# A change to a kernel

A Trainium2 kernel in raw Bass. Each change is traced through the code before it is run; then its result is given, and at the end why.

## The inputs

From the reference program:

~~~python
D_MODEL = 1024
BATCH = 1
SEQ = 1024
DEPTH = 1
HEAD_DIM = 128
ATTN_GROUPS = ((128, 1), (512, 4), (2048, 16))
N_GROUPS = 3
HEADS_PER_GROUP = 4
ATTN_QKV_W = N_GROUPS * HEADS_PER_GROUP * HEAD_DIM
ATTN_OUT = HEADS_PER_GROUP * HEAD_DIM
CONV_CH = 512
CONV_WIDTH = 31
N_MEM = 256
N_XHEADS = 4
XATTN_W = N_XHEADS * HEAD_DIM
N_BRANCH = 3
D_FF = 2816
FFN_CONV_WIDTH = 3
N_BUCKETS = 32
MAX_DISTANCE = 2048
N_REL_HEADS = N_GROUPS * HEADS_PER_GROUP
RMS_EPS = 1e-6
LN_EPS = 1e-5
N_IN = 3 * ATTN_QKV_W + 2 * CONV_CH + XATTN_W + N_BRANCH * D_MODEL
IN_SPLITS = (ATTN_QKV_W, 2 * ATTN_QKV_W, 3 * ATTN_QKV_W,
             3 * ATTN_QKV_W + CONV_CH, 3 * ATTN_QKV_W + 2 * CONV_CH,
             3 * ATTN_QKV_W + 2 * CONV_CH + XATTN_W)
kernel_name = "hybrid_gated_dilated_conformer_block"
_drawn_inputs = setup_inputs
def setup_inputs(seed: int = 0) -> dict:
    key = jax.random.key(seed)
    ks = iter(jax.random.split(key, 32))
    nrm = lambda shape, scale: scale * jax.random.normal(next(ks), shape, jnp.float32)
    L = DEPTH
    return {
        "x": nrm((BATCH, SEQ, D_MODEL), 1.0),
        "mem": nrm((BATCH, N_MEM, D_MODEL), 1.0),
        "rel_bias_table": nrm((N_BUCKETS, N_REL_HEADS), 0.2),
        "attn_norm_w": 1.0 + nrm((L, D_MODEL), 0.02),
        "w_in": nrm((L, D_MODEL, N_IN), D_MODEL ** -0.5),
        "b_gate": nrm((L, N_BRANCH * D_MODEL), 0.02),
        "q_norm_w": 1.0 + nrm((L, N_GROUPS, HEAD_DIM), 0.02),
        "k_norm_w": 1.0 + nrm((L, N_GROUPS, HEAD_DIM), 0.02),
        "w_attn_o": nrm((L, ATTN_OUT, D_MODEL), ATTN_OUT ** -0.5),
        "conv_dw_w": nrm((L, CONV_WIDTH, CONV_CH), CONV_WIDTH ** -0.5),
        "conv_dw_b": nrm((L, CONV_CH), 0.02),
        "conv_ln_w": 1.0 + nrm((L, CONV_CH), 0.02),
        "conv_ln_b": nrm((L, CONV_CH), 0.02),
        "w_conv_o": nrm((L, CONV_CH, D_MODEL), CONV_CH ** -0.5),
        "mem_norm_w": 1.0 + nrm((L, D_MODEL), 0.02),
        "w_mem_kv": nrm((L, D_MODEL, 2 * XATTN_W), D_MODEL ** -0.5),
        "xq_norm_w": 1.0 + nrm((L, HEAD_DIM), 0.02),
        "xk_norm_w": 1.0 + nrm((L, HEAD_DIM), 0.02),
        "w_cross_o": nrm((L, XATTN_W, D_MODEL), XATTN_W ** -0.5),
        "w_out": nrm((L, D_MODEL, D_MODEL), D_MODEL ** -0.5),
        "ffn_norm_w": 1.0 + nrm((L, D_MODEL), 0.02),
        "w_up": nrm((L, D_MODEL, 2 * D_FF), D_MODEL ** -0.5),
        "ffn_conv_w": nrm((L, FFN_CONV_WIDTH, 2 * D_FF), FFN_CONV_WIDTH ** -0.5),
        "ffn_conv_b": nrm((L, 2 * D_FF), 0.02),
        "w_down": nrm((L, D_FF, D_MODEL), D_FF ** -0.5),
    }
def setup_inputs(seed=0):
    import zlib
    import numpy as np
    out = dict(_drawn_inputs(seed))
    spreads = {}
    factors = {'rel_bias_table': 4.21,
     'attn_norm_w': 6.904,
     'b_gate': 8.0,
     'q_norm_w': 8.0,
     'k_norm_w': 8.0,
     'conv_dw_b': 22.068,
     'conv_ln_w': 33.485,
     'conv_ln_b': 35.491,
     'mem_norm_w': 8.0,
     'xq_norm_w': 8.0,
     'xk_norm_w': 8.0,
     'ffn_norm_w': 15.25,
     'ffn_conv_b': 15.006}
    for name, (base, spread) in spreads.items():
        noise = np.random.default_rng([zlib.crc32(name.encode()), seed]).standard_normal(out[name].shape)
        drawn = base * np.exp(spread * noise) if base else spread * noise
        out[name] = __import__('jax').numpy.asarray(drawn.astype(out[name].dtype))
    for name, factor in factors.items():
        out[name] = (out[name] * factor).astype(out[name].dtype)
    return out
~~~

## The kernel

This version passes the check below. Parts that the changes do not touch are left out, as marked.

~~~python
import math
from contextlib import ExitStack
import numpy as np
import concourse.bass as bass
from concourse import mybir
F32 = mybir.dt.float32
F32R = mybir.dt.float32r
ALU = mybir.AluOpType
ACT = mybir.ActivationFunctionType
AX = mybir.AxisListType
P = 128
S = 1024
D = 1024
NT = S // P
KT = D // P
CW = 512
HD = 128
NH = 4
NG = 3
# ... lines 20 to 22 left out
CONV_W = 31
CONV_CH = 512
FT = CONV_CH // P
N_MEM = 256
MT = N_MEM // P
# ... lines 28 to 34 left out
RING = 8
# ... lines 36 to 38 left out
V_FFN_NORM = V_MEM_NORM + KT
# ... lines 40 to 50 left out
V_DW = V_FW + 3 * 2 * NU
# ... lines 52 to 54 left out
NVECS = NV + NG + 1
# ... lines 56 to 85 left out
def build(nc, x, mem, rel_bias_table, attn_norm_w, w_in, b_gate, q_norm_w, k_norm_w, w_attn_o, conv_dw_w,
# ... lines 87 to 93 left out
    with ctx:
# ... lines 95 to 99 left out
        whi = at("whi", RING * slot_bytes, [RING, CW], F32R)
        wlo = at("wlo", 2 * RING * slot_bytes, [RING, CW], F32R)
# ... lines 102 to 104 left out
        SMALL = ACTS + 2 * KT * S * 4
        ident = at("ident", SMALL, [P])
        mirror_sb = at("mirror_sb", SMALL + 512, [P])
        vecs = at("vecs", SMALL + 1024, [NVECS])
# ... lines 109 to 120 left out
        psum = ctx.enter_context(nc.psum_tensor("psum", [P, 8, CW], F32))
# ... lines 122 to 136 left out
        def split_hi(act, turn, pos):
# ... lines 138 to 140 left out
            nc.scalar.copy(whi[:, pos, :], stage[:, pos, :]).then_inc(w_hi, 1)
        def split_lo(dve, turn, pos):
            dve.wait_ge(w_hi, RING * turn + pos + 1)
            nc.vector.tensor_tensor(wlo[:, pos, :], stage[:, pos, :], whi[:, pos, :].bitcast(F32),
                              ALU.subtract).then_inc(w_lo[pos % 2], 1)
        def wait_slot(pe, turn, pos):
            pe.wait_ge(w_lo[pos % 2], 4 * turn + pos // 2 + 1)
        def splits_act(act, turn, first=0, end=RING):
            for pos in range(first, end):
                split_hi(act, turn, pos)
        def splits_dve(dve, turn, first=0, end=RING):
            for pos in range(first, end):
# ... lines 153 to 158 left out
        for g in range(NG):
# ... lines 160 to 170 left out
            sources.append([piece(w_out, k, j * CW) for k in range(KT)])
        def load_turns(sp, first, last):
            for turn in range(first, last):
                for pos in range(RING):
                    load_slot(sp, turn, pos, sources[turn][pos])
        def three(pe, dst, lhs, rhs, first, last):
            nc.tensor.matmul(dst, lhs[1], rhs[0], start=first, stop=False, skip_group_check=True)
            nc.tensor.matmul(dst, lhs[0], rhs[1], start=False, stop=False, skip_group_check=True)
# ... lines 179 to 191 stand in the diff
                    mm.then_inc(gemm_done, 1)
                if between:
                    between(k)
        def wait_gemm(eng, index):
            if index < 2 * MT:
                chunk, last = index // MT, index % MT == MT - 1
            else:
                chunk, last = 2 + (index - 2 * MT) // NT, (index - 2 * MT) % NT == NT - 1
            if chunk < BASE_GLU // RING:
                turn = chunk
            elif chunk == BASE_GLU // RING:
# ... lines 203 to 227 left out
        class Rows:
            def __init__(self, before, rows, junk, tiles, batch, wcol, hi, lo, stat=0, banks=lambda b: (4, 5, 6, 7)):
                self.rows, self.junk, self.tiles, self.batch, self.wcol = rows, junk, tiles, batch, wcol
                self.hi, self.lo, self.stat, self.banks = hi, lo, stat, banks
                self.tile0 = before.tile0 + before.tiles if before else 0
                self.batch0 = before.batch0 + before.tiles // before.batch if before else 0
                self.bank0 = before.bank0 + before.tiles // before.batch * KT if before else 0
# ... lines 235 to 251 left out
        def rows_dve_scale(dve, r, b):
            dve.wait_ge(row_rstd, r.batch0 + b + 1)
            for t in range(b * r.batch, (b + 1) * r.batch):
                nc.vector.tensor_scalar(r.rows[:, t, :], r.rows[:, t, :], row_scale[:, r.stat + t:r.stat + t + 1],
                                        None, ALU.mult).then_inc(row_scaled, 1)
        def rows_pe_bank(pe, r, b, k):
# ... lines 258 to 260 left out
            if r.bank(b, k) < 2:
                pe.wait_ge(gemm_freed, io + 2 * NT)
            for i in range(r.batch):
                mm = nc.tensor.transpose(psum[:, r.bank(b, k), i * P:(i + 1) * P],
                                         r.rows[:, b * r.batch + i, k * P:(k + 1) * P], ident[:])
            mm.then_inc(row_tr, 1)
# ... lines 267 to 272 left out
        def rows_act_hi(act, r, b, which=range(KT)):
            for n, w, src, hi, _ in rows_parts(r, b, which):
                act.wait_ge(row_tr, n + 1)
                nc.scalar.activation(hi, src, ACT.Copy, scale=w).then_inc(row_hi, 1)
        def rows_dve_lo(dve, r, b, which=range(KT)):
            for n, w, src, hi, lo in rows_parts(r, b, which):
                dve.wait_ge(row_hi, n + 1)
                nc.vector.scalar_tensor_tensor(lo, src, w, hi.bitcast(F32), ALU.mult,
                                               ALU.subtract).then_inc(row_lo, 1)
# ... lines 282 to 319 left out
        param_loads.append((q_norm_w[0], rows_a[row:row + NG, :]))
        param_loads.append((k_norm_w[0], rows_a[row + NG:row + 2 * NG, :]))
        row += 2 * NG
# ... lines 323 to 334 left out
        hn_sq = sem("hn_sq")
# ... lines 336 to 338 left out
        hn_tr = sem("hn_tr")
        hn_hi = sem("hn_hi")
        hn_lo = sem("hn_lo")
# ... lines 342 to 351 left out
        o_read = sem("o_read")
        o_stored = [sem("o_stored_even"), sem("o_stored_odd")]
        bias_loaded = sem("bias_loaded")
        bias_flipped = sem("bias_flipped")
        bias_ready = sem("bias_ready")
        v_hi_done = sem("v_hi_done")
        kv_loaded = sem("kv_loaded")
        b_hi = sem("b_hi")
        b_lo = sem("b_lo")
        def norm_act_square(act, n, index, sq):
# ... lines 362 to 368 stand in the diff
                                    ALU.add).then_inc(hn_ss, 1)
        def norm_pool(pool, n):
            pool.wait_ge(hn_ss, n + 1)
            nc.gpsimd.tensor_scalar(meansq[:, 0:NH], sumsq[:, 0:NH], 1.0 / HD, RMS_EPS, ALU.mult,
                                    ALU.add).then_inc(hn_ms, 1)
            pool.wait_ge(hn_ms, n + 1)
            nc.gpsimd.tensor_tensor(rstd[:, n % 2, 0:NH], meansq[:, 0:NH], minus_half[:, 0:NH],
                                    ALU.pow).then_inc(hn_rstd, 1)
        def norm_dve_scale(dve, n, index, qn):
            dve.wait_ge(hn_rstd, n + 1)
# ... lines 379 to 385 stand in the diff
            pe.wait_ge(gemm_freed, index + 1)
# ... lines 387 to 410 stand in the diff
            return a[:, :, t * P:(t + 1) * P]
        def memory_stage():
            def sync(sp):
                sp.dma_start(mem_rows[:], mem.rearrange("(t p) d -> p t d", p=P)).then_inc(mem_loaded, 16)
                sp.dma_start(ident[:], identity).then_inc(ident_loaded, 16)
                for src, dst in param_loads:
                    sp.dma_start(dst, src).then_inc(params_loaded, 16)
                load_turns(sp, 0, 1)
# ... lines 419 to 426 left out
                sp.wait_ge(lines_copied, NG)
                sp.dma_start(bias_lines.rearrange("g h i -> h g i"), lines_sb[0:NH, :, :]).then_inc(lines_stored, 16)
            def scalar(act):
                rows_act_squares(act, mr, range(MT), lambda e, t: e.wait_ge(mem_loaded, 16))
# ... lines 431 to 439 left out
                for k in range(KT):
                    if k == 4:
                        values_hi(act, 0, MT, new_kv[2][:, 0, :])
# ... lines 443 to 448 left out
                values_hi(act, 1, MT + 1, new_kv[2][:, 1, :])
# ... lines 450 to 456 left out
            def vector(dve):
# ... lines 458 to 461 left out
                nc.vector.tensor_copy(vecs[:, 0:NV], psum[:, 0, 0:NV]).then_inc(vecs_ready, 1)
                dve.wait_ge(vecs_ready, 1)
                nc.vector.tensor_scalar(vecs[:, V_QS:V_QS + NG], vecs[:, V_QNORM:V_QNORM + NG], HD ** -0.5, None,
                                        ALU.mult).then_inc(vecs_ready, 1)
                nc.vector.tensor_scalar(vecs[:, V_QS + NG:V_QS + NG + 1], vecs[:, V_XQ:V_XQ + 1], HD ** -0.5, None,
                                        ALU.mult).then_inc(vecs_ready, 1)
# ... lines 468 to 490 left out
            def tensor(pe):
                pe.wait_ge(ident_loaded, 16)
                pe.wait_ge(row_scaled, MT)
# ... lines 494 to 499 left out
                for f in range(FT):
                    tr = nc.tensor.transpose(psum[:, 0, V_DW + f * CONV_W:V_DW + (f + 1) * CONV_W],
                                             dw_rows[0:CONV_W, f * P:(f + 1) * P], ident[0:CONV_W, 0:CONV_W])
                tr.then_inc(params_tr, 1)
# ... lines 504 to 539 left out
        sq = at("sq", off, [CW])
        qn = at("qn", off + 2048, [CW])
# ... lines 542 to 560 left out
        for turn in range(BASE_ATT // RING, BASE_ATT // RING + 3 * NG):
# ... lines 562 to 576 left out
        def w_sums_dve(dve, n, which):
# ... lines 578 to 581 left out
            for j in which:
# ... lines 583 to 585 left out
                nc.vector.tensor_tensor(dst, a, b, ALU.subtract).then_inc(t_sum, 1)
        class Tile:
            def __init__(self, kind, g, t, i):
                self.kind, self.g, self.t = kind, g, t
                self.index = 2 * MT + i
                self.turn = BASE_CROSS // RING if kind == "X" else BASE_ATT // RING + i // NT
                self.n = MT + 2 * NT * g + (NT if kind == "Q" else 0) + t
                self.v = MT + NT * g + t
                self.a = NT * g + t
                self.prev = kind == "Q" and (t > 0 if g == 0 else t % 2 == 1 if g == 1 else False)
                self.width = 2 * P if self.prev or kind == "X" else P
                self.qcol = V_QS + g
# ... lines 598 to 604 stand in the diff
        tiles = []
        for g in range(NG):
            for kind in "KVQ":
                tiles += [Tile(kind, g, t, len(tiles) + t) for t in range(NT)]
        tiles += [Tile("X", NG, t, len(tiles) + t) for t in range(NT)]
        N_TILES = len(tiles)
        NARROW = [tl.a for tl in tiles if tl.narrow]
        assert tiles[NT - 1].index == 2 * MT + NT - 1
        A_Q = NG * NT
# ... lines 614 to 616 left out
        def tile_of(part, i, kinds):
            return tiles[i] if i in part and tiles[i].kind in kinds else None
# ... lines 619 to 627 left out
        def pair_bank(tl, h):
            return psum[:, tl.low_bank if h < 2 else 7, h % 2 * 2 * P:(h % 2 + 1) * 2 * P].rearrange(
                "p (z d) -> p z d", z=2)
        def pair_parts(tl):
            halves = (psum[:, b, :].rearrange("p (h z d) -> p h z d", h=2, z=2) for b in (tl.low_bank, 7))
            return [(half[:, :, 0, :], half[:, :, 1, :]) for half in halves]
        def two(pe, dst, one, both, other, first, last):
            nc.tensor.matmul(dst, one, both, start=first, stop=False, skip_group_check=True)
            return nc.tensor.matmul(dst[:, 0, :], other, both[:, 0, :], start=False, stop=last, skip_group_check=True)
# ... lines 637 to 648 left out
        def feature_half(pe, bank, slots, acts, f, half, first, last, done, between=None):
            for k, s in enumerate(slots):
# ... lines 651 to 653 left out
                mm = three(pe, psum[:, bank + half, :],
# ... lines 655 to 657 left out
                if last:
                    mm.then_inc(w_freed, 1)
                elif half == 1 and k == len(slots) - 1:
                    mm.then_inc(done, 1)
# ... lines 662 to 673 left out
        def gate_features(pe, before, slots, step=None, start=0):
# ... lines 675 to 697 left out
        def conv_weight(f, tap):
            return vecs[:, V_DW + f * CONV_W + tap:V_DW + f * CONV_W + tap + 1]
# ... lines 700 to 711 left out
        def conv_step(dve, n):
# ... lines 713 to 716 left out
            if tap == CONV_W - 1:
# ... lines 718 to 723 left out
                step = nc.vector.tensor_scalar(total, src, w, vecs[:, V_DW_B + f:V_DW_B + f + 1], ALU.mult, ALU.add)
            else:
                step = nc.vector.scalar_tensor_tensor(u[:, f, 0:S] if tap == 0 else total, src, w, total,
                                                      ALU.mult, ALU.add)
# ... lines 728 to 730 left out
            for _, n in zip(range(count), conv_steps):
                conv_step(dve, n)
        def tiles_pe(pe, part, filler):
            first, end = part[0], part[-1] + 1
            for i in range(first, end + 4):
                if i < end:
                    tl = tiles[i]
                    if i == NT // 2:
# ... lines 739 to 744 stand in the diff
                        between = lambda k: None if k % 2 else rows_pe_bank(pe, xr, 1, (i - 2) * 4 + k // 2)
                    token_gemm(pe, tl.index, tl.turn, tl.lhs, tl.t == 0, tl.last, between)
                    if tl.kind == "V" and tl.t == 0:
                        pe.wait_ge(bias_loaded, 16 * (tl.g + 1))
                        if tl.g >= 1:
                            pe.wait_ge(s_read, NT * tl.g)
                        for j in range(2):
                            mm = nc.tensor.matmul(psum[:, 3 + j, :], mirror_sb[:],
                                                  hankel[:, 2 * j:2 * j + 2, :].rearrange("p h c -> p (h c)"),
                                                  start=True, stop=True)
# ... lines 755 to 761 stand in the diff
                    filler(j)
                tl = tile_of(part, i - 1, "KQX")
                if tl:
# ... lines 765 to 771 stand in the diff
                if tl:
                    pe.wait_ge(hn_lo, tl.n + 1)
                    if tl.kind == "Q":
                        if tl.a >= 1:
                            pe.wait_ge(s_read, tl.a)
                        if tl.t == 0:
                            pe.wait_ge(bias_ready, tl.g + 1)
                        c0 = (tl.t - tl.prev) * P
                        keys = [k[:, :, c0:c0 + tl.width] for k in kT]
# ... lines 781 to 788 left out
                    for h in range(NH):
                        dst = banks(3)[:, h * 2 * P:(h + 1) * 2 * P]
                        if tl.narrow:
                            mm = two(pe, dst.rearrange("p (z d) -> p z d", z=2), tl.qT[0][:, h, :],
                                     k_both[:, :, h, c0:c0 + P], tl.qT[1][:, h, :], True, True)
                        else:
                            mm = three(pe, dst[:, 0:tl.width], (tl.qT[0][:, h, :], tl.qT[1][:, h, :]),
                                       (keys[0][:, h, :], keys[1][:, h, :]), True, True)
                    mm.then_inc(s_done, 1)
                tl = tile_of(part, i - 3, "QX")
                if tl:
                    if tl.kind == "Q":
# ... lines 801 to 805 left out
                    for h in range(NH):
                        for kt in range(tl.width // P):
                            c = (h * tl.width // P + kt) * P
                            tr = nc.tensor.transpose(banks(5)[:, c:c + P], tl.sc[:, h, kt * P:(kt + 1) * P], ident[:])
                    tr.then_inc(tp_done, 1)
                tl = tile_of(part, i - 4, "QX")
                if tl:
                    pe.wait_ge(pt_lo_done, tl.a + 1)
                    if tl.kind == "X" and tl.t:
# ... lines 815 to 822 stand in the diff
                            probs = [half[:, c:c + P] for half in tl.pt]
                            ends = j == 0, j == tl.width // P - 1
                            if tl.paired:
                                dst = pair_bank(tl, h)
                                mm = two(pe, dst, probs[0], v_both[:, :, tl.t - tl.prev + j, h * HD:(h + 1) * HD],
                                         probs[1], *ends)
                                continue
                            if tl.kind == "Q":
                                vals = [half[:, tl.t - tl.prev + j, h * HD:(h + 1) * HD] for half in vT]
                                lhs, rhs = probs, vals
                            else:
                                vals = [half[:, j, h * HD:(h + 1) * HD] for half in mv]
                                lhs, rhs = vals, probs
                            mm = three(pe, psum[:, 7, h * HD:(h + 1) * HD], lhs, rhs, *ends)
                    mm.then_inc(o_done, 1)
        def tiles_act(act, part, at_tail):
            first, end = part[0], part[-1] + 1
            for i in range(first, end + 5):
                tl = tile_of(part, i, "KVQX")
                if tl:
# ... lines 843 to 846 left out
                    if tl.kind == "V":
# ... lines 848 to 850 left out
                    else:
                        norm_act_square(act, tl.n, tl.index, tl.sq)
                    if tl.last:
                        splits_act(act, tl.turn + 1, RING - 1)
                tl = tile_of(part, i - 1, "K")
# ... lines 856 to 858 left out
                tl = tile_of(part, i - 1, "QX")
                if tl:
                    norm_act_hi(act, tl.n, tl.qcol, tl.qT[0][:], (s_done, tl.a) if tl.a else None)
                tl = tile_of(part, i - 2, "QX")
# ... lines 863 to 874 left out
                if tl:
# ... lines 876 to 879 left out
                    nc.scalar.copy(tl.pt[0][:, 0:c], banks(5)[:, 0:c]).then_inc(pt_hi_done, 1)
                tl = tile_of(part, i - 2, "X")
                if tl:
                    act.wait_ge(l_recip, tl.t + 1)
                    for h in range(NH):
                        e = nc.scalar.activation(tl.sc[:, h, :], tl.sc[:, h, :], ACT.Copy,
                                                 scale=recip_l[:, tl.a % 2, h:h + 1])
                    e.then_inc(p_scaled, 1)
                tl = tile_of(part, i - 5, "Q")
                if tl:
                    act.wait_ge(o_read, 2 * tl.a + 2)
# ... lines 891 to 894 left out
                tl = tile_of(part, i - 4, "Q")
                if tl:
# ... lines 897 to 901 left out
                    copied.then_inc(o_read, 1)
                tl = tile_of(part, i - 4, "X")
                if tl:
# ... lines 905 to 907 left out
                    nc.scalar.copy(bact_tile(0, tl.t), bank_channels(7)).then_inc(b_hi, 1)
# ... lines 909 to 914 left out
        def tiles_dve(dve, part, free_time):
            first, end = part[0], part[-1] + 1
            for i in range(first, end + 4):
# ... lines 918 to 969 left out
                if tl:
                    c = NH * tl.width
                    dve.wait_ge(pt_hi_done, tl.a + 1)
                    nc.vector.tensor_tensor(tl.pt[1][:, 0:c], banks(5)[:, 0:c], tl.pt[0][:, 0:c].bitcast(F32),
                                            ALU.subtract).then_inc(pt_lo_done, 1)
                tl = tile_of(part, i - 4, "Q")
                if tl:
                    dve.wait_ge(o_read, 2 * tl.a + 1)
# ... lines 978 to 980 left out
                    total.then_inc(o_read, 1)
                free_time()
                tl = tile_of(part, i - 4, "X")
                if tl:
                    dve.wait_ge(b_hi, tl.t + 1)
                    nc.vector.tensor_tensor(bact_tile(1, tl.t), bank_channels(7),
                                            bact_tile(0, tl.t).bitcast(F32),
                                            ALU.subtract).then_inc(b_lo, 1)
# ... lines 989 to 998 left out
        def attention_stage():
            def sync(sp):
# ... lines 1001 to 1026 left out
                sp.wait_ge(hn_lo, MT)
                sp.wait_ge(gemm_freed, 2 * MT)
# ... lines 1029 to 1056 left out
        def glu_stage():
# ... lines 1058 to 1063 left out
            def tensor(pe):
                gate_features(pe, 0, glu_slots, start=2)
                pe.wait_ge(o_read, 2 * A_Q)
                pe.wait_ge(pt_lo_done, A_Q)
                value_features(pe, 0, range(BASE_GLU + RING, BASE_GLU + 2 * RING), act_pair)
            def scalar(act):
                glu_sigmoid(act, 1)
                for j in range(2):
                    act.wait_ge(o_stored[j], per_tile * NG * NT // 2)
# ... lines 1073 to 1078 left out
            def vector(dve):
# ... lines 1080 to 1082 left out
                for f in range(4):
# ... lines 1084 to 1087 left out
                    nc.vector.tensor_tensor(u[:, f, PAD:PAD + S], banks(4 + f % 2 * 2), glu_sig[:, f, :],
                                            ALU.mult).then_inc(prod_done, 1)
# ... lines 1090 to 1141 left out
        def channels_norm_pe(pe, s):
            if s in LN_STEPS:
# ... lines 1144 to 1149 left out
                for f in range(FT):
                    tr = nc.tensor.transpose(psum[:, 4 + q % 2, f * P:(f + 1) * P], u[:, f, q * P:(q + 1) * P], ident[:])
                tr.then_inc(ln_tr, 1)
            if s - 9 in LN_STEPS:
# ... lines 1154 to 1157 left out
                for f in range(FT):
                    tr = nc.tensor.transpose(psum[:, 6 + t % 2, f * P:(f + 1) * P], nrm[:, f * P:(f + 1) * P], ident[:])
                tr.then_inc(ln_back, 1)
        def channels_norm_dve(dve, q):
# ... lines 1162 to 1167 left out
            if q >= 2:
                t = q - 2
                dve.wait_ge(b_hi, NT + t + 1)
                nc.vector.tensor_tensor(bact_tile(1, t), swz[:, t % 2], bact_tile(0, t).bitcast(F32),
                                        ALU.subtract).then_inc(b_lo, 1)
            if q < NT:
# ... lines 1174 to 1176 left out
                nc.vector.tensor_scalar(nrm[:], psum[:, 4 + q % 2, :], m[:, 0:1], m[:, 3:4], ALU.subtract,
                                        ALU.mult).then_inc(ln_normed, 1)
        def channels_norm_pool(pool, q):
            if q < NT:
                m = moments[:, q % 2, :]
                pool.wait_ge(ln_aggr, q + 1)
                nc.gpsimd.tensor_scalar(m[:, 2:3], m[:, 1:2], 1.0, LN_EPS, ALU.mult, ALU.add).then_inc(ln_eps, 1)
                pool.wait_ge(ln_eps, q + 1)
                nc.gpsimd.tensor_tensor(m[:, 3:4], m[:, 2:3], minus_half[:, 0:1], ALU.pow).then_inc(ln_rstd, 1)
        def channels_norm_act(act, q):
            if 1 <= q <= NT:
# ... lines 1188 to 1197 left out
                nc.scalar.copy(bact_tile(0, t), swz[:, t % 2]).then_inc(b_hi, 1)
        def groups_mean_sync(sp):
            for j in range(2):
                sp.wait_ge(o_stored[j], per_tile * NG * NT // 2)
# ... lines 1202 to 1213 left out
        def group_weights_dve(dve):
# ... lines 1215 to 1219 left out
            dve.wait_ge(gstat_loaded, 16 * NG)
# ... lines 1221 to 1223 left out
            for g in range(NG):
                last = nc.vector.tensor_tensor(c_shift[:, g], c_low[:], neg[:, g], ALU.subtract)
            last.then_inc(cmb_min, 1)
            dve.wait_ge(cmb_exp, 1)
            for g in range(NG):
                last = nc.vector.tensor_tensor(c_le[:, g], c_exp[:, g], sums[:, g], ALU.mult)
# ... lines 1230 to 1233 left out
            for g in range(NG):
                last = nc.vector.tensor_tensor(c_f[:, g], c_exp[:, g], c_recip[:], ALU.mult)
            last.then_inc(cmb_weights, 1)
        def groups_mean_dve(dve, q):
# ... lines 1238 to 1240 left out
            if q < NT:
                dve.wait_ge(cmb_first, q + 1)
                mean = grp[:, q % 2, 0, :]
                for g in (1, 2):
                    if g == 2:
                        dve.wait_ge(cmb_part, q + 1)
                    for h in range(NH):
                        cols = slice(h * HD, (h + 1) * HD)
                        last = nc.vector.scalar_tensor_tensor(mean[:, cols], grp[:, q % 2, g, cols],
                                                              c_f[:, g, q, h:h + 1], mean[:, cols], ALU.mult, ALU.add)
                    last.then_inc(cmb_part if g == 1 else cmb_done, 1)
            if 1 <= q <= NT:
                t = q - 1
                dve.wait_ge(b_hi, 2 * NT + t + 1)
                nc.vector.tensor_tensor(bact_tile(1, t), bank_channels(4 + t % 2), bact_tile(0, t).bitcast(F32),
                                        ALU.subtract).then_inc(b_lo, 1)
        def groups_mean_act(act, q):
# ... lines 1258 to 1261 left out
            if q < NT:
                act.wait_ge(grp_loaded[q % 2], 16 * NG * (q // 2 + 1))
# ... lines 1264 to 1267 left out
            if 1 <= q <= NT:
                t = q - 1
                act.wait_ge(cmb_tr, t + 1)
                nc.scalar.copy(bact_tile(0, t), bank_channels(4 + t % 2)).then_inc(b_hi, 1)
        def groups_mean_pe(pe, s):
            if s >= 20 and (s - 20) % 5 == 0 and (s - 20) // 5 < NT:
# ... lines 1274 to 1279 left out
                for h in range(NH):
                    tr = nc.tensor.transpose(psum[:, 4 + t % 2, h * P:(h + 1) * P],
                                             grp[:, t % 2, 0, h * P:(h + 1) * P], ident[:])
                tr.then_inc(cmb_tr, 1)
# ... lines 1284 to 1292 left out
        def merged_hi(act, ks):
            for k in ks:
                wait_feature(act, gate_done, 3 + 3 * KT)
                act.wait_ge(sum_done, KT + k + 1)
                nc.scalar.copy(act_hi[:, k, :], merged[:, k, :]).then_inc(m_hi, 1)
        def merged_lo(dve, ks):
            for k in ks:
                dve.wait_ge(m_hi, k + 1)
                nc.vector.tensor_tensor(act_lo[:, k, :], merged[:, k, :], act_hi[:, k, :].bitcast(F32),
                                        ALU.subtract).then_inc(m_lo, 1)
# ... lines 1303 to 1307 left out
        def branch_stage(b, gate):
# ... lines 1309 to 1376 left out
            def branch_product(dve, f):
# ... lines 1378 to 1380 left out
                nc.vector.tensor_tensor(sig_at(f), quarters(pair(n, 4)), sig_at(f), ALU.mult).then_inc(prod_done, 1)
# ... lines 1382 to 1419 left out
        HB = H_BATCH * P
# ... lines 1421 to 1450 left out
        H_LAST_BANKS = (2, 3, 6, 7)
# ... lines 1452 to 1475 left out
        def h_pe_bank(pe, b, k):
# ... lines 1477 to 1479 left out
            for i in range(H_BATCH):
                mm = nc.tensor.transpose(psum[:, (2, 3, 6, 7)[k % 4], i * P:(i + 1) * P],
                                         h_rows[:, b * H_BATCH + i, k * P:(k + 1) * P], ident[:])
            mm.then_inc(row_tr, 1)
        def h_act_raw(act, b):
            for k in range(KT):
                act.wait_ge(row_tr, hr.bank0 + b * KT + k + 1)
                nc.scalar.activation(xt[b][:, k, :], psum[:, (2, 3, 6, 7)[k % 4], 0:HB], ACT.Copy,
                                     scale=vecs[:, V_FFN_NORM + k:V_FFN_NORM + k + 1]).then_inc(h_raw, 1)
        def h_last_act(act, k):
            act.wait_ge(row_tr, hr.bank0 + 3 * KT + (k | 1) + 1)
            nc.scalar.activation(xt[3][:, k, :], psum[:, H_LAST_BANKS[k // 2], k % 2 * HB:(k % 2 + 1) * HB], ACT.Copy,
                                 scale=vecs[:, V_FFN_NORM + k:V_FFN_NORM + k + 1]).then_inc(h_last[0], 1)
        def h_last_dve(dve, k):
            dve.wait_ge(row_tr, hr.bank0 + 3 * KT + (k | 1) + 1)
            nc.vector.tensor_scalar(xt[3][:, k, :], psum[:, H_LAST_BANKS[k // 2], k % 2 * HB:(k % 2 + 1) * HB],
                                    vecs[:, V_FFN_NORM + k:V_FFN_NORM + k + 1], None, ALU.mult).then_inc(h_last[1], 1)
        def h_last_pe(pe, k):
            for i in range(H_BATCH):
                mm = nc.tensor.transpose(psum[:, H_LAST_BANKS[k // 2], k % 2 * HB + i * P:k % 2 * HB + (i + 1) * P],
                                         h_rows[:, 3 * H_BATCH + i, k * P:(k + 1) * P], ident[:])
            mm.then_inc(row_tr, 1)
# ... lines 1502 to 1504 left out
        def h_act_hi(act, which):
            for n in which:
# ... lines 1507 to 1512 left out
                nc.scalar.copy(act_hi[:, k, h_cols(b)], xt[b][:, k, :]).then_inc(row_hi, 1)
        def h_dve_lo(dve, which):
            for n in which:
                b, k = H_PARTS[n]
                dve.wait_ge(row_hi, hr.bank0 + n + 1)
                nc.vector.tensor_tensor(act_lo[:, k, h_cols(b)], xt[b][:, k, :], act_hi[:, k, h_cols(b)].bitcast(F32),
                                        ALU.subtract).then_inc(row_lo, 1)
# ... lines 1520 to 1530 left out
        def t_dve_sum(dve, i, q):
# ... lines 1532 to 1549 left out
            nc.vector.tensor_tensor(t_raw(i, q), a, b, ALU.subtract).then_inc(t_sum, 1)
        def t_act_hi(act, which):
            for i, q in which:
# ... lines 1553 to 1555 left out
                nc.scalar.copy(t_half(i, 0, q), t_raw(i, q)).then_inc(t_hi, 1)
        def t_dve_lo(dve, which):
            for i, q in which:
                dve.wait_ge(t_hi, T_HALVES.index((i, q)) + 1)
                nc.vector.tensor_tensor(t_half(i, 1, q), t_raw(i, q), t_half(i, 0, q).bitcast(F32),
                                        ALU.subtract).then_inc(t_lo, 1)
# ... lines 1562 to 1579 left out
        def up_slot(i, part, ahead=False):
            return u_next[part][:, i - 1] if ahead else (u_hi, u_lo)[part][:, i - 1]
        def up_act_hi(act, U, half_U, par, i, ahead=False):
# ... lines 1583 to 1592 left out
            nc.scalar.copy(up_slot(i, 0, ahead), up_source(par, i)).then_inc(up_hi[i], 1)
        def up_dve_lo(dve, U, par, i, ahead=False):
            dve.wait_ge(up_hi[i], U + 1)
            nc.vector.tensor_tensor(up_slot(i, 1, ahead), up_source(par, i), up_slot(i, 0, ahead).bitcast(F32),
                                    ALU.subtract).then_inc(up_lo[i], 1)
# ... lines 1598 to 1615 left out
        def up_s1(act, U, par):
# ... lines 1617 to 1620 left out
            nc.scalar.copy(s1[:], psum[:, BANK_A[par], :]).then_inc(s1_done, 1)
        def up_q1(act, U, par):
# ... lines 1623 to 1626 left out
            nc.scalar.copy(q1[:], psum[:, BANK_A[par], :]).then_inc(q1_done, 1)
        def up_q2(act, U, par):
# ... lines 1629 to 1632 left out
            nc.scalar.copy(q2[:], psum[:, BANK_A[par], :]).then_inc(q2_done, 1)
        def up_c12(act, U, par):
            act.wait_ge(up_p[3], U + 1)
            nc.scalar.copy(yg[:, N2], psum[:, BANK_A[par], :]).then_inc(c12_done, 1)
# ... lines 1637 to 1665 left out
        def up_taps(dve, kind, U, par):
# ... lines 1667 to 1669 left out
            nc.vector.scalar_tensor_tensor(dst[:, 1:], src[:, 0:S - 1], up_param(V_FW + 2 * NU, kind, U), dst[:, 1:],
                                           ALU.mult, ALU.add).then_inc(tap, 1)
            dve.wait_ge(tap, 2 * U + 1)
            nc.vector.scalar_tensor_tensor(dst[:, 2:], src[:, 0:S - 2], up_param(V_FW, kind, U), dst[:, 2:],
                                           ALU.mult, ALU.add).then_inc(tap, 1)
# ... lines 1675 to 1678 left out
        def up_product(dve, U, par):
            dve.wait_ge(silu_done, U + 1)
            dve.wait_ge(tap_v, 2 * U + 2)
            nc.vector.scalar_tensor_tensor(g_buf[par][:], value[:], up_param(V_FB, 0, U), g_buf[par][:], ALU.add,
                                           ALU.mult).then_inc(gated_done, 1)
# ... lines 1684 to 1686 left out
        def up_mul(pe, U, par, i, ahead=False, between=None):
            pe.wait_ge(up_lo[i], U + 1)
            bank = (BANK_B if i == 2 else BANK_E if i in (7, 4) else BANK_A)[par]
            for k in range(HALF_K):
                mm = three(pe, psum[:, bank, :], [up_slot(i, part, ahead)[:, k, :] for part in range(2)],
                           [half[:, k, :] for half in moving[i]], k == 0 and i in (1, 2, 7), k == HALF_K - 1)
                if k == HALF_K - 1:
                    mm.then_inc(up_p[i], 1)
# ... lines 1695 to 1720 left out
        def w_out_stage():
# ... lines 1722 to 1732 left out
            def tensor(pe):
                pe.wait_ge(sig_done, 4 + 3 * KT)
                for j in range(2):
                    for t in range(NT):
                        tile = act_tile(slice(t * P, (t + 1) * P))
                        between = None
                        if j == 0 and t == 0:
                            def lhs(k, tile=tile):
                                pe.wait_ge(m_lo, k + 1)
                                return tile(k)
                        else:
                            lhs = tile
# ... lines 1745 to 1754 left out
            def scalar(act):
# ... lines 1756 to 1760 left out
                for t in range(NT):
# ... lines 1762 to 1765 left out
                    act.wait_ge(gemm_freed, io + NT + t + 1)
# ... lines 1767 to 1775 left out
            def vector(dve):
                def scale(b):
# ... lines 1778 to 1790 left out
                for j in range(2):
                    for t in range(NT):
# ... lines 1793 to 1801 left out
                        nc.vector.tensor_tensor(h_rows[:, t, cols], psum[:, n % 2, :], h_rows[:, t, cols],
                                                ALU.add).then_inc(gemm_freed, 1)
# ... lines 1804 to 1813 left out
        DOWN_ORDER = (2, 1, 7, 6, 4, 5, 3)
# ... lines 1815 to 1873 left out
        def down_his(act, step):
# ... lines 1875 to 1884 left out
            nc.scalar.copy(a_hi[pos][:], a_source(step)).then_inc(gs_hi_done, 1)
            act.wait_ge(w_loaded[pos], 16 * (T_DOWN + step // SLOTS + 1))
            nc.scalar.copy(d_hi[pos][:], d_raw[pos][:]).then_inc(w_hi, 1)
        def down_lows(dve, step):
            pos = step % SLOTS
            dve.wait_ge(gs_hi_done, step + 1)
            nc.vector.tensor_tensor(a_lo[pos][:], a_source(step), a_hi[pos][:].bitcast(F32),
                                    ALU.subtract).then_inc(gs_lo_done, 1)
            dve.wait_ge(w_hi, HI0 + step + 1)
            nc.vector.tensor_tensor(d_lo[pos][:], d_raw[pos][:], d_hi[pos][:].bitcast(F32),
                                    ALU.subtract).then_inc(w_lo[step % 2], 1)
# ... lines 1896 to 2053 left out
        def down_stage():
# ... lines 2055 to 2130 left out
            PRODUCT = {2: (BANKS_E, True, None, 1), 1: (BANKS_A, True, None, 1), 7: (BANKS_E, True, 0, 4),
# ... lines 2132 to 2134 left out
            def tensor(pe):
                for n, p in enumerate(DOWN_ORDER):
                    bank_set, fresh, read, _ = PRODUCT[p]
                    for k in range(W_HALF):
# ... lines 2139 to 2142 left out
                        for t in range(4):
# ... lines 2144 to 2150 left out
                            mm = three(pe, psum[:, bank_set[t], :], (a_hi[pos][:, tok], a_lo[pos][:, tok]),
# ... lines 2152 to 2160 left out
            def vector(dve):
                def add_product(n):
# ... lines 2163 to 2165 left out
                    for t in range(4):
# ... lines 2167 to 2170 left out
                        earlier = [m for m in range(n) if PRODUCT[DOWN_ORDER[m]][3] == q]
# ... lines 2172 to 2226 left out
~~~

## The check

Each version is built for the chip and then run in the instruction-level simulator with its race detector on. The run must end, and the outputs must be finite and agree with the reference within bounds. A version can fail by a data race, a semaphore race, a deadlock, NaN or inf, wrong values, a read of memory that it has not written, or a refusal by the build. The simulator fills memory that was never written with NaN and refuses most reads of bytes that still belong to an earlier tile.

## Change 1, to the kernel above

~~~diff
--- before.py
+++ after.py
@@ -179,13 +179,22 @@
             return nc.tensor.matmul(dst, lhs[0], rhs[0], start=False, stop=last, skip_group_check=True)
         gemm_done = sem("gemm_done")
         gemm_freed = sem("gemm_freed")
+        def in_turn_of_three(i):
+            return i < 3 * NT * NG
+        def gemm_bank(index):
+            i = index - 2 * MT
+            return (i) % 3 if i >= 0 and in_turn_of_three(i) else index % 2
+        def norm_bank(n):
+            g, t = divmod(n - MT, 2 * NT)
+            i = 3 * NT * g + t + (NT if t >= NT else 0)
+            return (i + 2) % 3 if n >= MT and in_turn_of_three(i) else 2
         def token_gemm(pe, index, turn, lhs, first, last, between=None):
             if index >= 2:
                 pe.wait_ge(gemm_freed, index - 1)
             for k in range(KT):
                 if first:
                     wait_slot(pe, turn, k)
-                mm = three(pe, psum[:, index % 2, :], lhs(k), (whi[:, k, :], wlo[:, k, :]), k == 0, k == KT - 1)
+                mm = three(pe, psum[:, gemm_bank(index), :], lhs(k), (whi[:, k, :], wlo[:, k, :]), k == 0, k == KT - 1)
                 if last:
                     mm.then_inc(w_freed, 1)
                 elif k == KT - 1:
@@ -362,7 +371,7 @@
             wait_gemm(act, index)
             if n >= 1:
                 act.wait_ge(hn_ss, n)
-            nc.scalar.activation(sq[:], psum[:, index % 2, :], ACT.Square).then_inc(hn_sq, 1)
+            nc.scalar.activation(sq[:], psum[:, gemm_bank(index), :], ACT.Square).then_inc(hn_sq, 1)
         def norm_dve_sum(dve, n, sq):
             dve.wait_ge(hn_sq, n + 1)
             nc.vector.tensor_reduce(sumsq[:, 0:NH], sq[:].rearrange("p (h d) -> p h d", h=NH), AX.X,
@@ -379,7 +388,7 @@
             if n >= 1:
                 dve.wait_ge(hn_tr, n)
             nc.vector.tensor_tensor(qn[:].rearrange("p (h d) -> p h d", h=NH),
-                                    psum[:, index % 2, :].rearrange("p (h d) -> p h d", h=NH),
+                                    psum[:, gemm_bank(index), :].rearrange("p (h d) -> p h d", h=NH),
                                     rstd[:, n % 2, 0:NH].unsqueeze(2).to_broadcast([P, NH, HD]),
                                     ALU.mult).then_inc(gemm_freed, 1)
         def norm_pe(pe, n, index, qn):
@@ -387,24 +396,25 @@
             if n >= 1:
                 pe.wait_ge(hn_lo, n)
             for h in range(NH):
-                tr = nc.tensor.transpose(psum[:, 2, h * HD:(h + 1) * HD], qn[:, h * HD:(h + 1) * HD], ident[:])
+                tr = nc.tensor.transpose(psum[:, norm_bank(n), h * HD:(h + 1) * HD], qn[:, h * HD:(h + 1) * HD], ident[:])
             tr.then_inc(hn_tr, 1)
-        bank2_heads = psum[:, 2, :].rearrange("p (h t) -> p h t", h=NH)
+        def norm_heads(n):
+            return psum[:, norm_bank(n), :].rearrange("p (h t) -> p h t", h=NH)
         def norm_act_hi(act, n, wcol, hi, free=None):
             act.wait_ge(hn_tr, n + 1)
             if free:
                 act.wait_ge(*free)
-            nc.scalar.activation(hi, bank2_heads, ACT.Copy, scale=vecs[:, wcol:wcol + 1]).then_inc(hn_hi, 1)
+            nc.scalar.activation(hi, norm_heads(n), ACT.Copy, scale=vecs[:, wcol:wcol + 1]).then_inc(hn_hi, 1)
         def norm_dve_lo(dve, n, wcol, hi, lo):
             dve.wait_ge(hn_hi, n + 1)
-            nc.vector.scalar_tensor_tensor(lo, bank2_heads, vecs[:, wcol:wcol + 1], hi.bitcast(F32), ALU.mult,
+            nc.vector.scalar_tensor_tensor(lo, norm_heads(n), vecs[:, wcol:wcol + 1], hi.bitcast(F32), ALU.mult,
                                            ALU.subtract).then_inc(hn_lo, 1)
         def values_hi(act, n, index, hi):
             wait_gemm(act, index)
-            nc.scalar.copy(hi, psum[:, index % 2, :]).then_inc(v_hi_done, 1)
+            nc.scalar.copy(hi, psum[:, gemm_bank(index), :]).then_inc(v_hi_done, 1)
         def values_lo(dve, n, index, hi, lo):
             dve.wait_ge(v_hi_done, n + 1)
-            nc.vector.tensor_tensor(lo, psum[:, index % 2, :], hi.bitcast(F32), ALU.subtract).then_inc(gemm_freed, 1)
+            nc.vector.tensor_tensor(lo, psum[:, gemm_bank(index), :], hi.bitcast(F32), ALU.subtract).then_inc(gemm_freed, 1)
         mem_tiles = [lambda k, t=t: (mem_hi[:, k, t * P:(t + 1) * P], mem_lo[:, k, t * P:(t + 1) * P])
                      for t in range(MT)]
         def key_cols(a, t):
@@ -598,7 +608,7 @@
                 self.lhs = act_tile(slice(t * P, (t + 1) * P)) if kind == "X" else group_tile(g, t)
                 self.last = t == NT - 1
                 self.paired = kind == "Q"
-                self.low_bank = 6 if kind == "Q" and g == NG - 1 else 2
+                self.low_bank = 6 if kind == "Q" and g == NG - 1 else gemm_bank(self.index)
                 self.narrow = kind == "Q" and self.width == P
                 self.sq, self.qn, self.qT, self.sc, self.pt = (
                     (x_sq, x_qn, x_qT, x_sc, x_pt) if kind == "X" else (sq, qn, qT, sc, pt))
@@ -739,6 +749,12 @@
                         pe.wait_ge(row_lo, xr.bank0 + 2 * KT)
                     if tl.kind == "X" and tl.t == 0:
                         pe.wait_ge(sig_done, FT - 1)
+                    if in_turn_of_three(i):
+                        other = tiles[i - 2] if i >= 2 else None
+                        if other and other.kind != "V":
+                            pe.wait_ge(hn_lo, other.n + 1)
+                        elif tile_of(part, i - 6, "Q"):
+                            pe.wait_ge(o_read, 2 * tiles[i - 6].a + 2)
                     between = None
                     if 2 <= i <= 3:
                         pe.wait_ge(row_scaled, xr.tile0 + NT)
@@ -755,7 +771,10 @@
                         mm.then_inc(bias_flipped, 1)
                 else:
                     j = i - end
-                    if j == 2:
+                    if in_turn_of_three(end - 1):
+                        if j < 2:
+                            pe.wait_ge(hn_lo, tiles[end - 2 + j].n + 1)
+                    elif j == 2:
                         pe.wait_ge(hn_lo, tiles[end - 1].n + 1)
                     if j == 3:
                         pe.wait_ge(p_done, tiles[end - 1].a + 1)
@@ -765,7 +784,7 @@
                     if tl.kind == "X" and tl.t == 0:
                         pe.wait_ge(sig_done, FT)
                     earlier = tile_of(part, i - 5, "QX")
-                    if earlier and earlier.paired:
+                    if earlier and earlier.paired and earlier.low_bank < 3:
                         pe.wait_ge(o_read, 2 * earlier.a + 2)
                     norm_pe(pe, tl.n, tl.index, tl.qn)
                 tl = tile_of(part, i - 2, "QX")
@@ -815,8 +834,6 @@
                         pe.wait_ge(b_lo, tl.t)
                     elif tl.a >= 1:
                         pe.wait_ge(o_read, 2 * tl.a)
-                    if tl.paired and tl.low_bank == 2:
-                        pe.wait_ge(hn_lo, max(other.n for other in tiles[:i] if other.kind != "V") + 1)
                     for h in range(NH):
                         for j in range(tl.width // P):
                             c = (h * tl.width // P + j) * P
~~~

### Trace

1. The hunks in order.
- `gemm_bank(index)`: `(index-4) % 3` for tiles 0..71, else `index % 2`. `norm_bank(n)`: `(i+2) % 3` for K/Q tiles, else 2. `token_gemm` writes `gemm_bank`.
- `norm_act_square`, `norm_dve_scale`, `values_hi` and `values_lo` read `gemm_bank`. `norm_pe` writes `norm_bank`; hi and lo read it through `norm_heads`.
- `low_bank` becomes `gemm_bank(self.index)` for Q in g 0 and 1, and stays 6 for g 2.
- `tiles_pe` gains a conditional wait before the gemm: `hn_lo` of tile i-2, or `o_read` of tile i-6.
- The tail waits on `hn_lo` of tiles end-2 and end-1 at j=0 and j=1, instead of j=2.
- The `o_read` wait before `norm_pe` now requires `low_bank < 3`. The `hn_lo` wait before the paired product is removed.

2. Does the arithmetic of `norm_bank` name the right tile? A K tile has n = 2+16g+t, so divmod gives (g, t) and i = 24g+t. A Q tile has n = 2+16g+8+t, so the remainder is 8+t and i = 24g+16+t. Both match the list order K, V, Q. For n = 0, 1 the test `n >= MT` fails and gives 2. An X tile has n = 50+t, giving i = 72+t and bank 2. Writer and readers share the function, so they agree.

3. The schedule: PE trip i issues gemm(i) in bank i%3, norm(i-1) in (i+1)%3, and the product of tile i-4 in (i-4)%3 = (i+2)%3. Each trip uses three different low banks, so the hazards lie between trips.

4. gemm(i) into bank i%3. Its last users are gemm(i-3), the product of i-6 (trip i-2) and norm(i-2) (trip i-1). `pe.wait_ge(gemm_freed, index - 1)` covers all tiles to i-2. `pe.wait_ge(hn_lo, other.n + 1)` covers norm(i-2), since the DVE reader comes after the ACT reader through `hn_hi`. Is the skipped `o_read` a hole? At trip i-1 its `earlier` is tile i-6, and norm(i-2) waited `o_read` 2a+2 there. If i-2 is V, i is 24g+10..17 and i-6 is 24g+4..11, never Q. The `elif` has nothing left to protect.

5. norm(i-1) into bank (i-2)%3. gemm(i-2) was read: gemm(i) already waited for that count. norm(i-4) was read: `pe.wait_ge(hn_lo, n)`. The product of i-5 shares the bank, and `earlier = tile_of(part, i - 5, "QX")` waits for both of its reads. With i=24: norm(23) goes to bank 1, and tile 19's product had 19%3 = 1, waited.

6. The product of i-4 in bank (i-1)%3, now without its `hn_lo` wait. The bank's latest content is gemm(i-1), whose result must have been consumed. norm(i-1), issued just before in the same trip, waits `pe.wait_ge(gemm_freed, index + 1)`. That needs tile i-1 not to be V. Low-bank products run at i = 20..27 and 44..51, so i-1 is 19..26 or 43..50, Q or K throughout. norm(i-3) used the same bank, and gemm(i-1) waited for its `hn_lo`. The product of i-7 is covered by `pe.wait_ge(o_read, 2 * tl.a)`. At i=20: bank 1, gemm(19) freed, norm(17) in 19%3 = 1 read. This replaces the removed wait fully.

7. First trips. Memory gemms have indices 0..3 in banks 0,1,0,1, norms in bank 2. Tile 0 (index 4, bank 0) waits freed 3, which includes index 2. Tile 1 (bank 1) waits freed 4. norm(0), n=2, waits `hn_lo` 2 and writes bank 2. gemm(2), bank 2, waits `hn_lo` 3. These are ordered. The xr row banks for trips 2 and 3 are not printed; the default is 4..7, and bank 2 already held norms then.

8. K to V: norm(7) at trip 8 sits in bank 0; gemm(9), bank 0, has `other` = tile 7, a K, and waits for it. gemm(10) has a V behind it; bank 1's former norm(5) was already waited for by gemm(7).

9. Can the earlier `hn_lo` wait hang? gemm(i) needs lo(i-2), hence hi(i-2). ACT does hi(i-2) in its trip i-1, after square(i-1), which needs gemm(i-1), already issued. The `free` argument `(s_done, tl.a)` needs the scores of tile i-3, issued at PE trip i-1. The last-tile `splits_act(act, tl.turn + 1, RING - 1)` precedes hi(i-2) when i-1 is last, but the slot it needs freed is one that gemm(i-1) releases. The DVE position of `norm_dve_lo` is left out. Its other printed work in trip i-1, pt low of i-4 and the `o_read` of i-5, needs PE trips up to i-1 only. No printed line puts lo(i-2) behind gemm(i).

10. Tail with end = 72. gemm 69, 70, 71 are in banks 0, 1, 2; norms 69, 70, 71 in 2, 0, 1. At j=0 `hn_lo` of tile 70 frees bank 0. norm(71) then goes to bank 1 after waiting for gemm(71)'s release, so bank 2 is free too; norm(69) was read before gemm(71). At j=1 `hn_lo` of tile 71 frees bank 1. The filler's banks are left out; `start=2` afterwards suggests four halves in banks 0..3, one per j, and j=3 keeps the `p_done` wait for bank 3. The j=1 wait needs the scores of tile 70 (trip 72), already issued. Group 2 products use banks 6 and 7, so the filler does not meet them.

11. Seam at 47/51: tile 47's product is in bank 2 at trip 51; norm(51) at trip 52, bank 53%3 = 2, waits for `o_read` of tile 47. Group 2 Q tiles have low bank 6, and dropping the norm's wait there is sound because norms use 0..2. The bank 6 handoffs between the transposes and products are untouched.

12. X tiles have index 76 upward, so banks alternate 0, 1 and norms use 2 as before. `w_out_stage` reads `psum[:, n % 2, :]`; its indices lie beyond the tiles, so `gemm_bank` gives `index % 2`. `pair_parts` and `pair_bank` both follow `tl.low_bank`. No new operand kind appears: outputs are whole 2 KiB fp32 banks. In `two` and `three` the `start` flag clears the whole bank's bits, per the Trainium skill's PSUM page; no accumulation group of another tile is open in that bank, since PE issues each group in full and matmuls complete in order.

13. Weighing: the riskiest new access is the product of i-4 into the bank gemm(i-1) just used, closed by `pe.wait_ge(gemm_freed, index + 1)` in `norm_pe(i-1)`. The remaining doubt is the unprinted DVE order and filler banks. Nothing printed breaks, so a pass is forecast.

Verdict before the run: it passes the check (chance of passing: 87 in 100).

### Result

The version passed the check.

## Why change 1 passed

A near version failed with a data race:

~~~text
PsumBankConflict: PSUM bank conflict (core 0): Activation READ(psum) and the earlier PE WRITE(psum) both use PSUM bank 2, partitions 0-31, and nothing orders them: the earlier instruction is PE instruction #233 and engine Activation is only synchronized with PE instructions through #214.
Prior Instruction I-1528 :  PE Matmult out=[dt.float32@psum_set+1024:[[4096, 128], [1, 512]]] in=[dt.float32r@wlo_51_set+1536:[[4096, 128], [1, 512]], dt.float32r@act_hi_52_set+3328:[[8192, 128], [1, 128]]] start_tensor_calc=False stop_tensor_calc=False tile_size=(128, 128) tile_position=(0, 0) 
[cut]
~~~

From that version to this one:

~~~diff
--- before.py
+++ after.py
@@ -752,6 +752,6 @@
                     if in_turn_of_three(i):
                         other = tiles[i - 2] if i >= 2 else None
-                        if i == 2 or other and other.kind != "V":
-                            pe.wait_ge(hn_lo, MT if i == 2 else other.n + 1)
+                        if other and other.kind != "V":
+                            pe.wait_ge(hn_lo, other.n + 1)
                         elif tile_of(part, i - 6, "Q"):
                             pe.wait_ge(o_read, 2 * tiles[i - 6].a + 2)
~~~

The handoff that the near version left open is at the first trips. For tile 0, n = 2, so `norm_bank` gives (0 + 2) % 3 = 2. For tile 2, `gemm_bank` gives 2 as well. PE issues norm(0) at trip 1 and gemm(2) at trip 2, while ACT and DVE may still be reading the transposed heads. The `gemm_freed` wait does not help, because `norm_dve_scale` raises it before the transpose. The protecting line is `pe.wait_ge(hn_lo, other.n + 1)`, which waits for 3. DVE's third `hn_lo` comes after `hn_hi`, so both readers of tile 0 are done.

The near version waited only for `MT` = 2 at `i == 2`, which the two memory norms already satisfy. Its message names a PE write in bank 2 (offset 1024 = 2 × 512). The operands are `wlo` at 1536 = 3 × 512 and `act_hi` at 3328 = 3 × 1024 + 2 × 128. That is the k = 3 step of tile 2's gemm. The Activation read is likely `norm_act_hi` of tile 0, because the message is cut. ACT was synchronized with PE only through #214, and the write is #233.

The deciding rule is in the message and in the Trainium skill's PSUM page: two engines on one bank and quadrant must be ordered.

On a chip. No chip run of this version is shown, and a pass in the simulator leaves that open.

The trace in hindsight. The forecast was right. Steps 4 and 7 decided it: gemm(i) waits for `hn_lo` of tile i-2, and for gemm(2) that is 3, exactly the wait the near version weakened.

Step 12 has false words: "outputs are whole 2 KiB fp32 banks". Each transpose in `norm_pe` writes 128 columns, and each head in `pair_bank` covers 256 columns (1 KiB). The heads' groups run one after another, so its conclusion stands.

Step 13 ranks the product of i-4 as riskiest, but the near version failed at the handoff from norm(0) to gemm(2).

The result settles, for the simulator, the doubts over the DVE order in step 9, the xr banks in step 7 and the filler banks in step 10. Those steps rested on left-out lines, and step 10's four halves were a guess.

To carry over. When matmul outputs and transposes start to rotate through the same PSUM banks, compute for the first trips which tile last used each bank, and check that the wait count includes that tile's last reader and not only earlier ones.
